# A change to a kernel

A Trainium2 kernel in raw Bass. Each change is traced through the code before it is run; then its result is given, and at the end why.

## The inputs

From the reference program:

~~~python
D_MODEL = 1024
BATCH = 1
SEQ = 256
DEPTH = 2
HEAD_DIM = 64
HEADS_A = 8
HEADS_B = 8
HEADS_C = 8
WIDTH = HEADS_A * HEAD_DIM
N_BRANCH = 3
ROPE_DIM = HEAD_DIM // 4
ROPE_THETA = 500000.0
MOBA_BLOCK = 256
MOBA_TOPK = 3
MOBA_Q_CHUNK = 32
IDX_HEADS = 8
IDX_DIM = 64
DSA_TOPK_MAX = 256
Q_BLOCK = 128
RMS_EPS = 1e-6
SECTION_SIZES = (
    WIDTH, WIDTH, WIDTH, WIDTH,
    WIDTH, WIDTH, WIDTH, WIDTH,
    WIDTH, WIDTH, WIDTH, WIDTH,
    IDX_HEADS * IDX_DIM, IDX_DIM, IDX_HEADS,
    HEADS_C,
    N_BRANCH * D_MODEL,
)
D_IN = sum(SECTION_SIZES)
SPLIT_POINTS = tuple(int(v) for v in np.cumsum(SECTION_SIZES)[:-1])
CTX_LEN = 256
GRID_W = 64
D_FF = 2816
N_MOD = 9
EPS = 1e-6
ROPE_BASE = 10000.0
MLA_HEADS = 8
MLA_NOPE = 64
MLA_ROPE = 32
MLA_V = 64
MLA_Q_LORA = 384
MLA_KV_LORA = 256
CONV_CH = 512
CONV_WIDTH = 31
GQA_HEADS = 8
GQA_KV_HEADS = 2
NA_HEADS = 8
WIN_H = 8
WIN_W = 16
EVEN_KV_COLS = MLA_KV_LORA + MLA_ROPE
EVEN_CONV_OFF = EVEN_KV_COLS + MLA_Q_LORA
def setup_inputs(seed=0):
    out = dict(first_inputs(seed))
    for name, value in second_inputs(seed + 1).items():
        if name != "x":
            out[name + "_2"] = value
    return out
def setup_inputs(seed=0):
    import zlib
    import numpy as np
    out = dict(_drawn_inputs(seed))
    spreads = {}
    factors = {'norm_gain': 3.953,
     'l0_mod_b_2': 3.499,
     'l0_ffn1_norm_2': 8.0,
     'l0_mix_norm_2': 8.0,
     'l0_mla_q_norm_2': 8.0,
     'l0_mla_w_uq_2': 3.094,
     'l0_mla_kv_norm_2': 8.0,
     'l0_mla_q_gain_2': 8.0,
     'l0_mla_k_gain_2': 8.0,
     'l0_conv_glu_b_2': 28.393,
     'l0_conv_dw_b_2': 27.893,
     'l0_conv_ln_g_2': 36.499,
     'l0_conv_ln_b_2': 41.616,
     'l0_ffn2_norm_2': 8.0,
     'l1_mod_b_2': 4.111,
     'l1_ffn1_norm_2': 8.0,
     'l1_mix_norm_2': 8.0,
     'l1_gqa_q_gain_2': 8.0,
     'l1_gqa_k_gain_2': 21.458,
     'l1_na_q_gain_2': 8.0,
     'l1_na_k_gain_2': 23.554,
     'l1_na_rpb_2': 64.0,
     'l1_ffn2_norm_2': 32.73}
    for name, (base, spread) in spreads.items():
        noise = np.random.default_rng([zlib.crc32(name.encode()), seed]).standard_normal(out[name].shape)
        drawn = base * np.exp(spread * noise) if base else spread * noise
        out[name] = __import__('jax').numpy.asarray(drawn.astype(out[name].dtype))
    for name, factor in factors.items():
        out[name] = (out[name] * factor).astype(out[name].dtype)
    return out
~~~

## The kernel

This version passes the check below. Parts that the changes do not touch are left out, as marked.

~~~python
from contextlib import ExitStack, contextmanager
import numpy as np
import concourse.bass as bass
from concourse import mybir
from concourse.alu_op_type import AluOpType as ALU
ACT = mybir.ActivationFunctionType
F32 = mybir.dt.float32
F32R = mybir.dt.float32r
AX_X = mybir.AxisListType.X
P = 128
D = 1024
KD = D // P
SEQ = 256
CTX = 256
TOK = SEQ + CTX
# ... lines 16 to 18 left out
WIDTH = HEADS * HD
KW = WIDTH // P
D_FF = 2816
KF = D_FF // P
KH = KF // 2
# ... lines 24 to 33 left out
SLOTS = 4
SLOT = KD * 256
BANKS = 8
ROTATING = 6
BANK = 512
PARTS = 4
# ... lines 40 to 55 left out
def fillers(nm):
# ... lines 57 to 60 left out
    if nm.startswith("b1"):
        l = int(nm[3])
        for j in range(12):
            out[j + 1].append(("merge", l, j))
    elif nm == "b2.0.att":
        for at, kind in ((1, "mean"), (2, "center"), (3, "square"), (4, "var"), (12, "root"), (13, "scale"), (14, "silu")):
            out[at].append((kind, 0, 0))
# ... lines 68 to 74 stand in the diff
            out[at].append(("split", 1, c))
    return out
def weight_plan():
    plan = []
# ... lines 79 to 92 left out
        for br in range(2):
# ... lines 94 to 96 left out
        for part in "qkvg":
# ... lines 98 to 100 left out
    for l in range(2):
# ... lines 102 to 116 left out
        fill(f"b2.{l}.att")
        plan += [(f"b2.{l}.out", 4, KD * 256)]
        if l == 0:
            mods("b2.0.n2")
        ffn(f"b2.{l}.ffn2")
# ... lines 122 to 128 stand in the diff
    for name, n in items:
        out[name] = (at, n)
        at += n
    return out, at
# ... lines 133 to 151 left out
    def __init__(self, before=None):
        self.before = before
# ... lines 154 to 160 left out
    def step(self, sem, label=None):
        n = self.count[sem.name] = self.count.get(sem.name, 0) + 1
        self.last = (sem.name, n, self.loop_name)
        for name in (label, self.next_label):
            if name is not None:
                assert name not in self.book.labels, name
                self.book.labels[name] = self.last
        self.next_label = None
        if self.loop_name is None:
            return n
        return self.turn * self.stride(self.loop_name, sem.name) + n
    def name_last(self, label):
        self.book.labels[label] = self.last
    def name_next(self, label):
        self.next_label = label
    def stride(self, loop, sem):
        return self.book.before.strides[loop, sem] if self.book.before else 1
    def at(self, label, shift=0, it=None):
        sem, n, loop = self.book.before.labels[label]
        if loop is None:
            return self.sems[sem], n
        stride = self.stride(loop, sem)
        if it is None and loop == self.loop_name:
            return self.sems[sem], self.turn * stride + (n + shift * stride)
        return self.sems[sem], n + (self.book.before.turns[loop] - 1 if it is None else it) * stride
    def new(self, label, shift=0, it=None):
        if self.book.before is None:
            return False
        sem, n, loop = self.book.before.labels[label]
        if self.loop_name is not None:
            return loop == self.loop_name or self.seen.get(sem, 0) < n
        value = self.at(label, shift, it)[1]
        if self.seen.get(sem, 0) >= value:
            return False
        self.seen[sem] = value
        return True
    @contextmanager
    def loop(self, engine, name, turns, first=0):
        before = dict(self.count)
# ... lines 200 to 210 left out
def program(nc, book, weights, d_const, d_param, d_x, d_ctx, d_bias, d_out):
    plan = weight_plan()
    stage_of, start = [], {}
# ... lines 214 to 217 left out
    chunks_of, piece_of, n_pieces = {}, {}, 0
# ... lines 219 to 223 left out
    with ExitStack() as ctx:
        def sb(name, shape):
            return ctx.enter_context(nc.sbuf_tensor(name, shape, F32))
        SLAB = 31880
        slab_at = (nc.sbuf_base + 63) // 64 * 64
# ... lines 229 to 235 left out
        h_hi, h_lo = (ffn_part(f"h_{n}", KD, TOK) for n in ("hi", "lo"))
        hidden_hi, hidden_lo = (ffn_part(f"hidden_{n}", KH, TOK) for n in ("hi", "lo"))
        w_hi, w_lo = (ffn_part(f"w_{n}", PARTS, KH * P) for n in ("hi", "lo"))
        ring_at = (nc.sbuf_base + 31) // 32 * 32
        wring = sb("wring", [P, SLOTS, SLOT])
        ring_lo = nc.alloc_sbuf_tensor_at("ring_lo", [P, SLOTS, SLOT], F32R, offset=ring_at)
# ... lines 242 to 253 left out
        AREAS = ((2 * KD * TOK, 2 * KD * TOK + 2 * KH * TOK), (2 * KD * TOK + 2 * KH * TOK + PARTS * KH * P, SLAB))
# ... lines 255 to 260 left out
        landed = [ctx.enter_context(nc.semaphore(f"weights_landed{i}")) for i in range(SLOTS)]
# ... lines 262 to 273 left out
        class Space:
            def __init__(self):
                self.at = [a for a, _ in AREAS]
            def take(self, *shape, area=0):
                n = int(np.prod(shape))
                v = slab[:, self.at[area]:self.at[area] + n]
                self.at[area] += n
                assert self.at[area] <= AREAS[area][1], (area, self.at)
                if len(shape) == 2:
                    v = v.rearrange("p (a b) -> p a b", a=shape[0])
                if len(shape) == 3:
                    v = v.rearrange("p (a b c) -> p a b c", a=shape[0], b=shape[1])
                return v
        def flat(v):
            return v.rearrange("p a b -> p (a b)")
        s1 = Space()
        qT = [s1.take(KW, SEQ) for _ in range(3)]
# ... lines 291 to 297 stand in the diff
        qiT = slab[:, probs_at:probs_at + KW * SEQ].rearrange("p (a b) -> p a b", a=KW)
        work = slab[:, probs_at + KW * SEQ:probs_at + KW * SEQ + 2 * BANK].rearrange("p (a b) -> p a b", a=2)
        more_gates = s1.take(4, SEQ, area=1)
# ... lines 301 to 306 stand in the diff
        fz = s1.take(4, 16, area=1)
        csT = s1.take(SEQ, area=1)
        cq = s1.take(QT, 8, area=1)
        top8 = s1.take(8, area=1)
# ... lines 311 to 347 left out
        def slot_of(c):
            return wring[:, c % SLOTS, :]
# ... lines 350 to 358 left out
        def units_of(kind):
            out = []
            if kind in ("moba", "dsa", "fox"):
                br = ("moba", "dsa", "fox").index(kind)
                for pair in range(4):
                    lanes = []
                    for half in range(2):
                        rows, hh = slice(HD * half, HD * half + HD), 2 * pair + half
                        lanes.append(dict(head=hh, rows=rows, mms=[
                            [(qT[br][rows, pair, 0:P], kT[br][rows, pair, 0:P])],
                            [(qT[br][rows, pair, P:SEQ], kT[br][rows, pair, :])]],
                            v=[vv[br][:, t, HD * hh:HD * hh + HD] for t in range(2)]))
# ... lines 371 to 377 stand in the diff
                return [(m_qn[rows, hh // 2, q], m_kn[rows, hh // 2, keys]),
                        (m_qr[a:a + 32, hh // 4, q], m_kr[a:a + 32, keys])]
            if kind == "mla_lat":
                for pair in range(4):
                    for q in range(QT):
                        out.append(dict(
# ... lines 384 to 388 left out
                            first=q == 0, last=q == 1, dst=(h_hi[:, pair, 0:SEQ], h_lo[:, pair, 0:SEQ]), gate=None))
            if kind == "mla_ctx":
                for pair in range(4):
                    out.append(dict(
# ... lines 393 to 398 left out
                        first=True, last=True, dst=(h_hi[:, pair, SEQ:TOK], h_lo[:, pair, SEQ:TOK]), gate=None))
            if kind in ("gqa", "na"):
                for j in range(4):
                    o = j + 4 * (kind == "na")
                    for q in range(QT):
# ... lines 404 to 411 left out
                        out.append(dict(
                            kind=kind, pair=j, q=q, lanes=lanes, blocks=[(0, TOK)], width=TOK,
                            av=[(i, slice(P * i, P * i + P), slice(P * q, P * q + P)) for i in range(4)],
                            first=q == 0, last=q == 1, dst=(h_hi[:, o, 0:SEQ], h_lo[:, o, 0:SEQ]), gate=None))
# ... lines 416 to 469 left out
        def piece_number(nm, half, i=0):
            return piece_of[start[f"{nm}_in0"][0]] + half * PIECES + i
        def tile_number(nm, half, t=0):
# ... lines 473 to 477 left out
        def raw_piece(c, i):
            if i < 2 * KH:
                return slot_of(c)[:, 0:KD * 256].rearrange("p (k n) -> p k n", n=256)[:, :, P * (i % 2):P * (i % 2) + P]
            return slot_of(c)[:, 0:KH * P].rearrange("p (k n) -> p k n", n=P)
        def part_piece(parts, q, i):
            n = KD if i < 2 * KH else KH
            return parts[:, q % PARTS, 0:n * P].rearrange("p (k n) -> p k n", n=P)
        def mixer_hi(q):
# ... lines 486 to 491 stand in the diff
            if nm in ("b1.0", "b1.1"):
# ... lines 493 to 499 stand in the diff
            E = Engine(book, sems)
            sp.dma_start(prm[:, :], d_param).then_inc(s_first, 16)
            sp.dma_start(cst[:, 0:EARLY], d_const[:, 0:EARLY]).then_inc(s_first, 16)
            for i in range(2):
                sp.dma_start(x[:, KH_X * i:KH_X * i + KH_X, 0:SEQ], d_x[:, KH_X * i:KH_X * i + KH_X, :]).then_inc(s_x, 16)
            for c, s in enumerate(stage_of):
                first = max(a for a in start[s] if a <= c)
# ... lines 507 to 512 left out
                if k >= lead + SLOTS:
                    if k > lead + SLOTS:
                        continue
                    with E.loop(sp, s, turns, first=1) as it:
                        for u in range(SLOTS):
                            if E.new(f"w{first + lead + u}", shift=-1):
                                sp.wait_ge(*E.at(f"w{first + lead + u}", shift=-1))
                            sp.dma_start(slot_of(first + lead + u)[:, 0:w],
                                         weights[s][bass.ds(it * SLOTS + (lead + u), 1), :, :].rearrange("a p w -> (a p) w"))\
                              .then_inc(landed[(first + lead + u) % SLOTS], 16)
# ... lines 523 to 527 left out
                sp.dma_start(slot_of(c)[:, 0:w], weights[s][base, :, :]).then_inc(landed[c % SLOTS], 16)
# ... lines 529 to 532 left out
                if s == "b2.1.in" and k == 4:
                    if E.new("b2.1.ffn1_out.x7"):
                        sp.wait_ge(*E.at("b2.1.ffn1_out.x7"))
                    for r in range(4):
                        for hh in range(HEADS):
                            q, part = divmod(r, 2)
# ... lines 539 to 546 left out
        def _(pe):
            E = Engine(book, sems)
            state = dict(c=0, bank=0, o=0, rotating=BANKS)
            occupant = {}
            def take(label, rotating=None, fixed=None):
                rotating = rotating or state["rotating"]
                b = state["bank"] % rotating if fixed is None else fixed
                if fixed is None:
                    state["bank"] = (b + 1) % rotating
                if b in occupant:
                    if E.new(occupant[b] + "'"):
                        pe.wait_ge(*E.at(occupant[b] + "'"))
                occupant[b] = label
                book.banks[label] = b
                return psum[:, b, :]
# ... lines 562 to 568 left out
            def features(nm, c, w, cols, rhs, N, tiles, first=0, rotating=None):
                per = BANK // N
                wv = w[:, 0:len(rhs) * cols].rearrange("p (k n) -> p k n", n=cols)
                for t in range(tiles):
                    if t % per == 0:
                        label = f"{nm}.{first + t // per}"
                        acc = take(label, rotating)
                    for k, (r, lab) in enumerate(rhs):
                        if t == 0 and lab:
                            if E.new(lab):
                                pe.wait_ge(*E.at(lab))
                        mm = product(acc[:, N * (t % per):N * (t % per) + N], wv[:, k, P * t:P * t + P], r, k, len(rhs))
                    if t % per == per - 1 or t == tiles - 1:
                        if t == tiles - 1 and c is not None:
                            E.name_next(f"w{c}")
                        mm.then_inc(projected, 1)
                        E.step(projected, label)
            def features3(nm, c, rhs, N, tiles, first=0, rotating=None, close=True):
                per = BANK // N
                lo = mixer_lo(c)
                for t in range(tiles):
                    q = piece_of[c] + t
                    if t % per == 0:
                        label = f"{nm}.{first + t // per}"
                        acc = take(label, rotating)
                    out = acc[:, N * (t % per):N * (t % per) + N]
                    pe.wait_ge(weights_split, q + 1)
                    for k, (r_hi, r_lo, ready) in enumerate(rhs):
                        if t == 0 and ready:
                            if E.new(ready):
                                pe.wait_ge(*E.at(ready))
                        nc.tensor.matmul(out, mixer_hi(q)[:, k, :], r_hi, start=(k == 0), stop=False)
                        nc.tensor.matmul(out, mixer_hi(q)[:, k, :], r_lo, start=False, stop=False)
                        mm = nc.tensor.matmul(out, lo[:, k, P * t:P * t + P], r_hi, start=False, stop=(k == len(rhs) - 1))
                    if t == tiles - 1 and close:
                        E.name_next(f"w{c}")
                    mm.then_inc(piece_multiplied, 1)
                    E.step(piece_multiplied, label if t % per == per - 1 or t == tiles - 1 else None)
            def tokens3(nm, c, lhs, halves, toks, first=0, close=True):
# ... lines 608 to 610 left out
                lo = mixer_lo(c)
                pe.wait_ge(weights_split, piece_of[c] + halves[-1] + 1)
                for i, t in enumerate(toks):
# ... lines 614 to 618 left out
                    last = close and i == len(toks) - 1
                    for k, (l_hi, l_lo, ready) in enumerate(lhs):
                        if ready:
                            if E.new(ready):
                                pe.wait_ge(*E.at(ready))
                        hi = w_hi[:, q % PARTS:q % PARTS + len(halves), P * k:P * k + P]
                        nc.tensor.matmul(out2, l_hi[:, P * t:P * t + P], hi, start=(k == 0), stop=False)
                        mm = nc.tensor.matmul(out2, l_lo[:, P * t:P * t + P], hi, start=False, stop=False)
                        if last and k == len(lhs) - 1 and len(halves) == 2:
                            mm.then_inc(piece_multiplied, 1)
# ... lines 629 to 631 left out
                    if last:
                        E.name_next(f"w{c}")
                        mm.then_inc(piece_multiplied, 1)
                        E.step(piece_multiplied, label)
# ... lines 636 to 641 stand in the diff
                wv = w[:, 0:len(lhs) * cols].rearrange("p (k n) -> p k n", n=cols)
                for t in range(ntok):
                    if t % per == 0:
                        label = f"{nm}.{first + t // per}"
# ... lines 646 to 835 left out
            def conv_sums(what):
                acc = take(f"b2.0.conv.{what}", ROTATING)
                for t in range(4):
                    ready = f"b2.0.conv.{'y' if what == 'mean' else 'sq'}{t}"
# ... lines 840 to 844 left out
            def conv_spread(what):
                acc = take(f"b2.0.conv.{what}", ROTATING)
                ready = "b2.0.conv.mean'" if what == "center" else "b2.0.conv.root"
# ... lines 848 to 892 left out
            def ffn(nm, nn, N):
# ... lines 894 to 930 left out
                for half in range(2):
# ... lines 932 to 957 left out
                    for o in range(KD):
# ... lines 959 to 963 left out
                        ready = [3 * (tile + k + 1) for k in range(KH)] if o == 0 else None
# ... lines 965 to 998 left out
            def rotate_pieces(nm):
                for H in head_norms(nm)[0]:
                    if H["rope"]:
                        N = H["rope"][2]
                        rotate(f"{H['name']}.r", H["view"][:, 0:N], "rot_pair", f"{H['name']}.n", N)
            pe.wait_ge(s_first, 32)
            for l in range(2):
# ... lines 1006 to 1009 left out
                def rotate_bank(br, i):
                    part, buf = (("q", qT[br]), ("k", kT[br]))[i // 2]
# ... lines 1012 to 1063 left out
                mm.then_inc(multiplied, 1)
                E.step(multiplied, f"{nm}.cs")
                branch_projections(2, "vg")
                attention(f"{nm}.att")
# ... lines 1068 to 1081 stand in the diff
            rhs = normed("b2.0.nm", TOK)
            state["rotating"] = 7
            for j in range(7):
                if j == 5:
# ... lines 1086 to 1096 left out
            def up_tile(label, view, wv, cols, rhs):
                acc = take(label)
                for k, (r, ready) in enumerate(rhs):
                    if E.new(ready):
                        pe.wait_ge(*E.at(ready))
# ... lines 1102 to 1139 left out
            for j in range(4):
                c, w = next_chunk()
                features3("b2.0.out", c, [(h_hi[:, k, :], h_lo[:, k, :], mixed_ready("b2.0", k)) for k in range(KD)],
                          TOK, 2, first=2 * j)
# ... lines 1144 to 1180 left out
            for j in range(4):
                c, w = next_chunk()
                features3("b2.1.out", c, [(h_hi[:, k, 0:SEQ], h_lo[:, k, 0:SEQ], mixed_ready("b2.1", k)) for k in range(KD)],
                          SEQ, 2, first=j)
# ... lines 1185 to 1188 left out
        def _(act):
# ... lines 1190 to 1195 left out
            def norm(nm, ahead=None):
                N = NORM_N[nm]
# ... lines 1198 to 1211 left out
            def context_squares():
                act.wait_ge(s_ctx, 16)
                for k in range(KD):
                    if k >= 4:
                        if E.new(f"context.c{k - 4}"):
                            act.wait_ge(*E.at(f"context.c{k - 4}"))
                    A(squares[:, k % 4, 0:CTX], x[:, k, SEQ:TOK], ACT.Square).then_inc(rooted, 1)
                    act.wait_ge(rooted, E.step(rooted, f"context.sq{k}"))
                A(rs[2 * GW:P, 0:P], bank("context.sum")[2 * GW:P, 0:P], ACT.Sqrt, scale=1.0 / D, bias=C("eps")[2 * GW:P, :]).then_inc(rooted, 1)
                act.wait_ge(rooted, E.step(rooted, "context.sum'"))
# ... lines 1222 to 1241 left out
                act.wait_ge(rooted, E.step(rooted, "joint.sum'"))
            def round_piece(c, i):
                q = piece_of[c] + i
# ... lines 1245 to 1250 stand in the diff
                    round_piece(c, i)
            def mixer_ahead(nm):
                return lambda i: round_piece(*piece_ahead(nm, i))
# ... lines 1254 to 1259 left out
            def modulate(nm, l, which, N, ahead):
# ... lines 1261 to 1265 left out
                for k in range(KD):
# ... lines 1267 to 1273 left out
                    A(h_hi[:, k, 0:N], squares[:, k % 4, 0:N], ACT.Copy).then_inc(shifted, 1)
                    act.wait_ge(shifted, E.step(shifted, f"{nm}.hi{k}"))
# ... lines 1276 to 1367 left out
            def ffn(nm, N, beside=None):
                def gate(half, i, turn=None):
# ... lines 1370 to 1436 left out
            for l in range(2):
# ... lines 1438 to 1466 left out
                for j in range(2):
                    lab = f"{nm}.qi{j}.0"
                    A(flat(qiT[:, 2 * j:2 * j + 2, :]), bank(lab), ACT.Copy).then_inc(copied, 1)
# ... lines 1470 to 1472 left out
                A(kiT, bank(lab, SEQ), ACT.Copy).then_inc(copied, 1)
                act.wait_ge(copied, E.step(copied, lab + "'"))
                lab = f"{nm}.wl.0"
                A(flat(wl), bank(lab, 32), ACT.Copy).then_inc(copied, 1)
# ... lines 1477 to 1484 left out
                for hh in range(HEADS):
                    if hh >= 2:
                        if E.new(f"{nm}.isc{hh - 2}"):
                            act.wait_ge(*E.at(f"{nm}.isc{hh - 2}"))
                    lab = f"{nm}.ix{hh}"
                    A(work[:, hh % 2, 0:CAUSAL], bank(lab, CAUSAL), ACT.Relu).then_inc(copied, 1)
# ... lines 1491 to 1496 stand in the diff
            rows_beside("b2.0.n1")
            ffn("b2.0.ffn1", TOK, "b2.0.n1")
            norm("b2.0.nm", mixer_ahead("b2.0.nm"))
            modulate("b2.0.nm", 0, 1, TOK, mixer_ahead("b2.0.nm"))
            rows_beside("b2.0.nm")
            projections = chunks_of["b2.0.in"]
            dst = [m_ckv[:, 0, :], m_ckv[:, 1, :], m_kr, m_cq[:, 0, :], m_cq[:, 1, :], m_cq[:, 2, :]]
            for i in range(6):
                lab = f"b2.0.in.{i}"
                A(dst[i], bank(lab), ACT.Copy).then_inc(copied, 1)
# ... lines 1507 to 1573 left out
            dst = [g_ck] + [g_nk[:, t, :] for t in range(4)]
# ... lines 1575 to 1648 left out
        def _(dve):
# ... lines 1650 to 1655 left out
            def norm(nm, gain=None, to=None, ahead=None, early=True):
                N = NORM_N[nm]
# ... lines 1658 to 1667 left out
            def joint_norm(nm, ahead):
# ... lines 1669 to 1692 left out
                for k in range(KD):
                    V.scalar_tensor_tensor(out=x[:, k, 0:SEQ], in0=x[:, k, 0:SEQ], scalar=R("final", k, 1), in1=scale,
                                           op0=ALU.mult, op1=ALU.mult).then_inc(normed, 1)
                    dve.wait_ge(normed, E.step(normed, "final.rs'" if k == KD - 1 else None))
            def scaled(nm, gain, to, ahead, early=True):
                N = NORM_N[nm]
                scale = psum[:, E.bank(f"{nm}.rs"), 0:N]
                for k in range(KD + 2):
# ... lines 1701 to 1703 left out
                    if k >= 2 and ahead:
                        plain = h_plain[:, k - 2, :] if gain is not None and to is None else squares[:, (k - 2) % 4, 0:N]
                        if E.new(f"{nm}.hi{k - 2}"):
                            dve.wait_ge(*E.at(f"{nm}.hi{k - 2}"))
                        V.tensor_tensor(h_lo[:, k - 2, 0:N], plain, h_hi[:, k - 2, 0:N].bitcast(F32), ALU.subtract).then_inc(normed, 1)
                        dve.wait_ge(normed, E.step(normed, f"{nm}.h{k - 2}"))
                    if k < KD:
                        if to == "joint":
                            V.scalar_tensor_tensor(out=squares[:, k % 4, 0:SEQ], in0=x[:, k, 0:SEQ], scalar=gain[:, k:k + 1],
                                                   in1=scale[:, 0:SEQ], op0=ALU.mult, op1=ALU.mult).then_inc(normed, 1)
                            E.step(normed)
                            V.tensor_tensor(squares[:, k % 4, SEQ:TOK], x[:, k, SEQ:TOK], scale[:, SEQ:TOK], ALU.mult).then_inc(normed, 1)
                            dve.wait_ge(normed, E.step(normed, f"{nm}.t{k}"))
                        elif gain is not None:
                            V.scalar_tensor_tensor(out=h_plain[:, k, :], in0=x[:, k, 0:N], scalar=gain[:, k:k + 1], in1=scale,
                                                   op0=ALU.mult, op1=ALU.mult).then_inc(normed, 1)
                            dve.wait_ge(normed, E.step(normed, f"{nm}.t{k}"))
                        else:
                            V.tensor_tensor(squares[:, k % 4, 0:N], x[:, k, 0:N], scale, ALU.mult).then_inc(normed, 1)
                            dve.wait_ge(normed, E.step(normed, f"{nm}.t{k}"))
                        if k == KD - 1:
# ... lines 1725 to 1730 stand in the diff
                E.step(weights_split)
            def split_chunk(c):
                for i in range(2):
                    split_piece(c, i)
# ... lines 1735 to 1744 left out
            def prepare(nm, l, which, gain):
                a = 24 * which + 8
                V.scalar_tensor_tensor(out=mscale[:, :, :].rearrange("p a b -> p (a b)"),
                                       in0=mods[:, l, a:a + 8, :].rearrange("p a b -> p (a b)"), scalar=1.0,
                                       in1=R(gain), op0=ALU.add, op1=ALU.mult).then_inc(scales_prepared, 1)
                dve.wait_ge(scales_prepared, E.step(scales_prepared, f"{nm}.mscale"))
            def rope(nm, view, cos, sin, lab, N):
# ... lines 1752 to 1755 left out
                V.tensor_tensor(b, b, sin, ALU.mult).then_inc(roped, 1)
                dve.wait_ge(roped, E.step(roped))
                V.tensor_tensor(view, view, cos, ALU.mult).then_inc(roped, 1)
# ... lines 1759 to 1761 left out
            def attention(nm):
# ... lines 1763 to 1765 left out
                for t in range(n + 3):
                    if t < n:
                        u = units[t]
                        G, st = len(u["blocks"]), stat[:, t % 4, :]
                        for i, lane in enumerate(u["lanes"]):
# ... lines 1771 to 1785 left out
                            if u["kind"] == "na":
                                V.tensor_tensor(S[:, 0:SEQ], S[:, 0:SEQ], g_bias[:, 2 * lane["head"] + u["q"], :], ALU.add).then_inc(probs_ready, 1)
                                dve.wait_ge(probs_ready, E.step(probs_ready))
                            for g, (a, w) in enumerate(u["blocks"]):
                                at = G * i + g
                                V.tensor_reduce(st[:, at:at + 1], S[:, a:a + w], AX_X, ALU.max, negate=True).then_inc(probs_ready, 1)
                                dve.wait_ge(probs_ready, E.step(probs_ready, f"{nm}.mx{t}.{i}" if g == G - 1 else None))
# ... lines 1793 to 1795 left out
                    if 1 <= t <= n:
# ... lines 1797 to 1801 left out
                        V.reciprocal(st[:, 8:8 + 2 * G], st[:, 4:4 + 2 * G]).then_inc(probs_ready, 1)
                        dve.wait_ge(probs_ready, E.step(probs_ready))
                        for i in range(2):
                            for g, (a, w) in enumerate(u["blocks"]):
                                pv, at = probs[:, v % 3, BANK * i + a:BANK * i + a + w], 8 + G * i + g
                                V.tensor_scalar(pv, pv, st[:, at:at + 1], None, ALU.mult).then_inc(probs_ready, 1)
                                dve.wait_ge(probs_ready, E.step(probs_ready, f"{nm}.p{v}.{i}" if g == G - 1 else None))
# ... lines 1809 to 1813 left out
                    if t >= 3:
                        v = t - 3
                        u = units[v]
                        if u["first"]:
                            state["ol"] = f"{nm}.O{v}"
# ... lines 1819 to 1831 stand in the diff
                i, k = divmod(n, TAPS)
                out = m_yc[:, i, :].rearrange("p (g s) -> p g s", g=2)
                src, wk = m_y[:, i, :, k:k + SEQ], R("dw_w", TAPS * i + k, 1)
                if k == 0:
                    V.tensor_scalar(out, src, wk, R("dw_b", i, 1), ALU.mult, ALU.add).then_inc(tap_added, 1)
# ... lines 1837 to 1840 left out
            def split_weights(nm, half, i, turn=None):
# ... lines 1842 to 1844 left out
                if turn is None:
                    dve.wait_ge(weights_rounded, q + 1)
                else:
                    dve.wait_ge(weights_rounded, turn * 8 + (q + 1))
                V.tensor_tensor(part_piece(w_lo, q, i), raw_piece(c, i), part_piece(w_hi, q, i).bitcast(F32),
                                ALU.subtract).then_inc(weights_split, 1)
                E.step(weights_split, f"w{c}" if i >= 2 * KH or i % 2 else None)
            def ffn(nm, l, N, which):
                a = 24 * which + 16
                V.tensor_scalar(mscale[:, :, :].rearrange("p a b -> p (a b)"),
                                mods[:, l, a:a + 8, :].rearrange("p a b -> p (a b)"), 0.5, None, ALU.mult).then_inc(scales_prepared, 1)
                dve.wait_ge(scales_prepared, E.step(scales_prepared))
                def hidden(half, i, turn=None):
# ... lines 1858 to 1861 left out
                    if turn is None:
                        dve.wait_ge(gated, m + 1)
                        dve.wait_ge(piece_multiplied, q + 1)
                        hi, lo = hidden_hi[:, t, 0:N], hidden_lo[:, t, 0:N]
                        ahead = 0
                    else:
                        dve.wait_ge(gated, turn * SLOTS + (m + 1))
                        dve.wait_ge(piece_multiplied, turn * 8 + (q + 1))
                        hi, lo = (v[:, bass.ds(turn * SLOTS + t, 1), 0:N].rearrange("p a b -> p (a b)")
# ... lines 1871 to 1948 left out
            for l in range(2):
# ... lines 1950 to 1952 left out
                def rope_bank(br, i):
                    part, buf = (("q", qT[br]), ("k", kT[br]))[i // 2]
# ... lines 1955 to 1991 left out
                for hh in range(HEADS):
# ... lines 1993 to 1996 left out
                    for q in range(QT):
# ... lines 1998 to 2000 left out
                        last = f"{nm}.isc{hh}" if q == 1 else None
# ... lines 2002 to 2019 left out
                V.tensor_scalar(dsa_mask, isc, TAKEN / 2, -BLOCKED, ALU.is_le, ALU.mult).then_inc(combined, 1)
# ... lines 2021 to 2027 left out
                for a in (0, HD):
                    V.tensor_scalar(csT[a:a + 8, :], b[a:a + 8, 0:SEQ], -1.0, None, ALU.mult).then_inc(combined, 1)
# ... lines 2030 to 2033 left out
                for n in range(3):
                    for j in range(2):
                        for i in range(2):
# ... lines 2037 to 2041 left out
                            mg, gt = merged[:, k:k + 2, :], gates((KD * n + k) // 2)
                            b = b.rearrange("p (a b) -> p a b", a=2)
                            V.scalar_tensor_tensor(out=mg if n == 0 else gt, in0=gt, scalar=1.0, in1=b,
                                                   op0=ALU.add, op1=ALU.mult).then_inc(combined, 1)
                            dve.wait_ge(combined, E.step(combined, lab + "'"))
# ... lines 2047 to 2052 stand in the diff
                    V.scalar_tensor_tensor(out=xv, in0=bank(lab).rearrange("p (a b) -> p a b", a=2), scalar=0.5, in1=xv,
                                           op0=ALU.mult, op1=ALU.add).then_inc(combined, 1)
# ... lines 2055 to 2060 stand in the diff
            ffn("b2.0.ffn1", 0, TOK, 0)
            add_mod_bias(0, 12, 24)
            prepare("b2.0.nm", 0, 1, "b2.0.mix_norm")
            norm("b2.0.nm", ahead=mixer_ahead("b2.0.nm"), early=False)
            projections = chunks_of["b2.0.in"]
# ... lines 2066 to 2069 left out
            def glu(t):
# ... lines 2071 to 2073 left out
                V.tensor_tensor(m_y[:, t, :, PAD:PAD + SEQ], m_ca[:, t, :].rearrange("p (g s) -> p g s", g=2),
                                m_gate[:, t, :].rearrange("p (g s) -> p g s", g=2), ALU.mult).then_inc(combined, 1)
                dve.wait_ge(combined, E.step(combined, f"b2.0.conv.glu{t}"))
            V.tensor_scalar(R("q_gain_n", 0, 2), R("q_gain_n", 0, 2), 96 ** -0.5, None, ALU.mult).then_inc(combined, 1)
# ... lines 2078 to 2157 left out
def chunked(w, cols):
    k, n = w.shape[0] // P, w.shape[1] // cols
    return np.ascontiguousarray(w.reshape(k, P, n, cols).transpose(2, 1, 0, 3)).reshape(n, P, k * cols)
# ... lines 2161 to 2208 left out
    return np.concatenate([out[n] for n in CONST], 1)
def lay_out(I):
    W = {}
    for l in range(2):
        w = I["w_in"][l]
        for br in range(3):
            for i, part in enumerate("qkvg"):
                a = WIDTH * (4 * br + i)
                W[f"b1.{l}.{part}{br}"] = chunked(w[:, a:a + WIDTH], 256)
        W[f"b1.{l}.qi"] = chunked(w[:, 6144:6656], 256)
# ... lines 2219 to 2225 stand in the diff
        for f in ("ffn1", "ffn2"):
            w2 = g(f + "_w_in").reshape(D, 2, KF, P).transpose(0, 2, 1, 3).reshape(D, 2 * D_FF)
            W[f"b2.{l}.{f}_in0"], W[f"b2.{l}.{f}_in1"] = np.split(chunked(w2, 256), 2)
            for half in range(2):
                W[f"b2.{l}.{f}_out{half}"] = chunked(g(f + "_w_out")[KH * P * half:KH * P * (half + 1)], P)
# ... lines 2231 to 2280 left out
def kernel(**inputs):
    import concourse.bacc as bacc
    from concourse.bass_utils import run_bass_kernel_spmd
    W, arrays = lay_out({n: np.asarray(v) for n, v in inputs.items()})
# ... lines 2285 to 2294 left out
~~~

## The check

Each version is built for the chip and then run in the instruction-level simulator with its race detector on. The run must end, and the outputs must be finite and agree with the reference within bounds. A version can fail by a data race, a semaphore race, a deadlock, NaN or inf, wrong values, a read of memory that it has not written, or a refusal by the build. The simulator fills memory that was never written with NaN and refuses most reads of bytes that still belong to an earlier tile.

## Change 1, to the kernel above

~~~diff
--- before.py
+++ after.py
@@ -68,7 +68,7 @@
         for at, c in ((12, 0), (13, 1)):
             out[at].append(("split", 0, c))
     if nm.startswith("b1"):
-        for c in range(1, 12):
+        for c in range(1, 14):
             out[c].append(("split", l, c))
     if nm == "b2.1.att":
         for at, c in ((2, 0), (4, 1)):
@@ -122,7 +122,7 @@
     return plan
 def split_stage(s):
     return ".ffn" in s or s in ("b2.0.in", "b2.0.out", "b2.1.in", "b2.1.out") or s[0:3] == "b1." and s[5:] in (
-        "merge",) + tuple(f"{part}{br}" for part in "qkvg" for br in range(3))
+        "merge", "branch", "out") + tuple(f"{part}{br}" for part in "qkvg" for br in range(3))
 LOOPED = {s: (n % SLOTS, n // SLOTS) for s, n, _ in weight_plan() if "_in" in s}
 def columns(items):
     at, out = 0, {}
@@ -291,7 +291,11 @@
         kT = [s1.take(KW, SEQ) for _ in range(3)]
         values_at = s1.at[0]
         vv = [s1.take(QT, WIDTH) for _ in range(3)]
-        gg = [s1.take(KW, SEQ, area=i // 2) for i in range(3)]
+        gates_at = []
+        gg = []
+        for i in range(3):
+            gates_at.append(s1.at[i // 2])
+            gg.append(s1.take(KW, SEQ, area=i // 2))
         probs_at = s1.at[1]
         probs1 = s1.take(3, 2 * BANK, area=1)
         probsT1 = flat(squares[:, :, :]).rearrange("p (a b) -> p a b", a=2)
@@ -301,6 +305,15 @@
         kiT = s1.take(SEQ, area=1)
         merged = slab[:, values_at:values_at + KD * SEQ].rearrange("p (a b) -> p a b", a=KD)
         oT = gg
+        def rounded(name, at, *shape):
+            return nc.alloc_sbuf_tensor_at(name, [P] + list(shape), F32R, offset=slab_at + 4 * at)
+        keys_at = AREAS[0][0] + 3 * KW * SEQ
+        heads_lo = [rounded(f"heads_lo{i}", at, KW, SEQ) for i, at in enumerate(gates_at)]
+        heads_hi2 = rounded("heads_hi2", keys_at + KW * SEQ, KW, SEQ)
+        merged_lo = rounded("merged_lo", values_at, KD, SEQ)
+        merged_hi = [rounded("merged_hi0", values_at + KD * SEQ, KW, SEQ), rounded("merged_hi1", keys_at + 2 * KW * SEQ, KW, SEQ)]
+        def heads_hi(br, pair):
+            return heads_hi2[:, pair, :] if br == 2 else h_hi[:, 4 * br + pair, SEQ:TOK]
         isc = s1.take(CAUSAL, area=1)
         dsa_mask = s1.take(CAUSAL, area=1)
         wl = s1.take(QT, 16, area=1)
@@ -371,7 +384,8 @@
                     out.append(dict(
                         kind=kind, lanes=lanes, blocks=[(0, P), (P, SEQ)], width=CAUSAL,
                         av=[(0, slice(0, SEQ), slice(0, SEQ)), (1, slice(SEQ, CAUSAL), slice(P, SEQ))],
-                        first=True, last=True, dst=oT[br][:, pair, :], gate=gg[br][:, pair, :]))
+                        first=True, last=True, dst=(oT[br][:, pair, :], heads_hi(br, pair), heads_lo[br][:, pair, :]),
+                        gate=gg[br][:, pair, :]))
             def mla_parts(hh, q, keys):
                 rows = slice(HD * (hh % 2), HD * (hh % 2) + HD)
                 a = 32 * (0, 2, 1, 3)[hh % 4]
@@ -486,6 +500,10 @@
             return w_hi[:, q % PARTS, 0:KD * P].rearrange("p (k n) -> p k n", n=P)
         def mixer_lo(c):
             return ring_lo[:, c % SLOTS, :].rearrange("p (k n) -> p k n", n=256)
+        def branch_part(c, i):
+            return slice(KW * 256 * i, KW * 256 * i + KW * 256)
+        def last_chunks(l):
+            return chunks_of[f"b1.{l}.branch"] + chunks_of[f"b1.{l}.out"]
         def branch_chunks(l):
             return [c for br in range(3) for part in "qkvg" for c in chunks_of[f"b1.{l}.{part}{br}"]] + chunks_of[f"b1.{l}.merge"]
         def piece_ahead(nm, i):
@@ -493,7 +511,7 @@
                 return branch_chunks(int(nm[3]))[i // 2], i % 2
             return chunks_of[nm.replace(".nm", ".in")][i // 2], i % 2
         def attended_split(nm, l, c):
-            return (chunks_of[f"b1.{l}.merge"] if nm.startswith("b1") else chunks_of[nm.replace("att", "out")])[c]
+            return (chunks_of[f"b1.{l}.merge"] + last_chunks(l)[0:2] if nm.startswith("b1") else chunks_of[nm.replace("att", "out")])[c]
         block = ctx.enter_context(nc.Block())
         @block.sync
         def _(sp):
@@ -636,6 +654,26 @@
                     elif i % per == per - 1 or i == len(toks) - 1:
                         mm.then_inc(projected, 1)
                         E.step(projected, label)
+            def branch_features(nm, c, rhs):
+                for i in range(2):
+                    q = piece_of[c] + i
+                    label = f"{nm}.{i}"
+                    acc = take(label)
+                    hi = w_hi[:, q % PARTS, 0:KW * 256].rearrange("p (k n) -> p k n", n=256)
+                    lo = ring_lo[:, c % SLOTS, branch_part(c, i)].rearrange("p (k n) -> p k n", n=256)
+                    pe.wait_ge(weights_split, q + 1)
+                    for t in range(2):
+                        out, cols = acc[:, SEQ * t:SEQ * t + SEQ], slice(P * t, P * t + P)
+                        for k, (r_hi, r_lo, ready) in enumerate(rhs):
+                            if E.new(ready):
+                                pe.wait_ge(*E.at(ready))
+                            nc.tensor.matmul(out, hi[:, k, cols], r_hi, start=(k == 0), stop=False)
+                            nc.tensor.matmul(out, hi[:, k, cols], r_lo, start=False, stop=False)
+                            mm = nc.tensor.matmul(out, lo[:, k, cols], r_hi, start=False, stop=(k == KW - 1))
+                    if i == 1:
+                        E.name_next(f"w{c}")
+                    mm.then_inc(piece_multiplied, 1)
+                    E.step(piece_multiplied, label)
             def tokens(nm, c, w, cols, a, b, lhs, ntok, first=0, close=True):
                 n = b - a
                 per = BANK // n
@@ -1068,14 +1106,15 @@
                 for n in range(3):
                     for j in range(2):
                         c, w = next_chunk()
-                        features(f"{nm}.y{n}{j}", c, w, 512, [(oT[n][:, k, :], f"{nm}.att.o{4 * n + k}") for k in range(KW)],
-                                 SEQ, 4)
+                        branch_features(f"{nm}.y{n}{j}", c, [(heads_hi(n, k), heads_lo[n][:, k, :], f"{nm}.att.o{4 * n + k}")
+                                                             for k in range(KW)])
                 for j in range(4):
                     c, w = next_chunk()
                     if l == 1:
                         for k in (2 * j, 2 * j + 1):
                             context_sums(k)
-                    features(f"{nm}.out{j}", c, w, 256, [(merged[:, k, :], f"{nm}.mg{k // 2}") for k in range(KD)], SEQ, 2)
+                    features3(f"{nm}.out{j}", c, [(merged_hi[k // KW][:, k % KW, :], merged_lo[:, k, :], f"{nm}.ml{k // 2}")
+                                                  for k in range(KD)], SEQ, 2)
             joint_norm("b2.0.n1")
             ffn("b2.0.ffn1", "b2.0.n1", TOK)
             norm("b2.0.nm")
@@ -1245,6 +1284,9 @@
                 act.wait_ge(landed[c % SLOTS], 16 * (c // SLOTS + 1))
                 if q >= PARTS:
                     act.wait_ge(piece_multiplied, q - PARTS + 1)
+                if ".branch" in stage_of[c]:
+                    A(w_hi[:, q % PARTS, 0:KW * 256], slot_of(c)[:, branch_part(c, i)], ACT.Copy).then_inc(weights_rounded, 1)
+                    return
                 A(mixer_hi(q), slot_of(c).rearrange("p (k n) -> p k n", n=256)[:, :, P * i:P * i + P], ACT.Copy).then_inc(weights_rounded, 1)
             def round_chunk(c):
                 for i in range(2):
@@ -1491,6 +1533,18 @@
                     act.wait_ge(copied, E.step(copied, lab + "'"))
                 copy_branch(2, "kvg")
                 attention(f"{nm}.att")
+                last = last_chunks(l)
+                for m in range(2, 10):
+                    if 6 <= m:
+                        for n in ((0, 1), (2, 3), (), ())[m - 6]:
+                            if E.new(f"{nm}.mg{n}"):
+                                act.wait_ge(*E.at(f"{nm}.mg{n}"))
+                            A(merged_hi[n // 2][:, 2 * (n % 2):2 * (n % 2) + 2, :], merged[:, 2 * n:2 * n + 2, :], ACT.Copy).then_inc(copied, 1)
+                            act.wait_ge(copied, E.step(copied, f"{nm}.mh{n}"))
+                            if m < 8:
+                                round_piece(last[m], n % 2)
+                    if not 6 <= m < 8:
+                        round_chunk(last[m])
             context_squares()
             joint_norm(ffn_ahead("b2.0.ffn1"))
             modulate("b2.0.n1", 0, 0, TOK, ffn_ahead("b2.0.ffn1"))
@@ -1725,6 +1779,12 @@
                             E.name_last(f"{nm}.rs'")
             def split_piece(c, i):
                 q = piece_of[c] + i
+                if ".branch" in stage_of[c]:
+                    dve.wait_ge(weights_rounded, q + 1)
+                    V.tensor_tensor(ring_lo[:, c % SLOTS, branch_part(c, i)], slot_of(c)[:, branch_part(c, i)],
+                                    w_hi[:, q % PARTS, 0:KW * 256].bitcast(F32), ALU.subtract).then_inc(weights_split, 1)
+                    E.step(weights_split)
+                    return
                 raw = slot_of(c).rearrange("p (k n) -> p k n", n=256)[:, :, P * i:P * i + P]
                 dve.wait_ge(weights_rounded, q + 1)
                 V.tensor_tensor(mixer_lo(c)[:, :, P * i:P * i + P], raw, mixer_hi(q).bitcast(F32), ALU.subtract).then_inc(weights_split, 1)
@@ -1819,13 +1879,19 @@
                         if u["last"]:
                             o = bank(state["ol"], SEQ)
                             if u["gate"] is not None:
-                                V.tensor_tensor(u["dst"], o, u["gate"], ALU.mult).then_inc(probs_ready, 1)
+                                raw, hi, lo = u["dst"]
+                                V.tensor_tensor(raw, o, u["gate"], ALU.mult).then_inc(probs_ready, 1)
+                                dve.wait_ge(probs_ready, E.step(probs_ready, state["ol"] + "'"))
+                                V.tensor_copy(hi, raw).then_inc(probs_ready, 1)
+                                dve.wait_ge(probs_ready, E.step(probs_ready))
+                                V.tensor_tensor(lo, raw, hi.bitcast(F32), ALU.subtract).then_inc(probs_ready, 1)
+                                dve.wait_ge(probs_ready, E.step(probs_ready))
                             else:
                                 hi, lo = u["dst"]
                                 V.tensor_copy(hi, o).then_inc(probs_ready, 1)
                                 dve.wait_ge(probs_ready, E.step(probs_ready))
                                 V.tensor_tensor(lo, o, hi.bitcast(F32), ALU.subtract).then_inc(probs_ready, 1)
-                            dve.wait_ge(probs_ready, E.step(probs_ready, state["ol"] + "'"))
+                                dve.wait_ge(probs_ready, E.step(probs_ready, state["ol"] + "'"))
                             E.name_last(f"{nm}.o{v}")
             state = {}
             def tap(n):
@@ -2047,6 +2113,14 @@
                             if n:
                                 V.tensor_tensor(mg, mg, gt, ALU.add).then_inc(combined, 1)
                                 dve.wait_ge(combined, E.step(combined, f"{nm}.mg{k // 2}" if n == 2 else None))
+                            if n == 2:
+                                if E.new(f"{nm}.mh{k // 2}"):
+                                    dve.wait_ge(*E.at(f"{nm}.mh{k // 2}"))
+                                V.tensor_tensor(merged_lo[:, k:k + 2, :], mg, merged_hi[k // KW][:, k % KW:k % KW + 2, :].bitcast(F32),
+                                                ALU.subtract).then_inc(combined, 1)
+                                E.step(combined, f"{nm}.ml{k // 2}")
+                            if 2 * n + j < 6:
+                                split_piece(last_chunks(l)[2 * n + j + 2], i)
                 for j in range(4):
                     lab = f"{nm}.out{j}.0"
                     xv = x[:, 2 * j:2 * j + 2, 0:SEQ]
@@ -2055,6 +2129,8 @@
                     dve.wait_ge(combined, E.step(combined, lab + "'"))
                     for k in (2 * j, 2 * j + 1):
                         E.name_last(f"{nm}.out.x{k}")
+                    if j < 2:
+                        split_chunk(last_chunks(l)[8 + j])
             add_mod_bias(0, 0, 12)
             prepare("b2.0.n1", 0, 0, "b2.0.ffn1_norm")
             joint_norm("b2.0.n1", ffn_ahead("b2.0.ffn1"))
@@ -2219,7 +2295,8 @@
         ki = w[:, 6656:6720]
         W[f"b1.{l}.misc"] = chunked(np.concatenate([ki, ki, w[:, 6720:6736]], 1), 144)
         W[f"b1.{l}.merge"] = chunked(w[:, 6736:], 256)
-        W[f"b1.{l}.branch"] = np.concatenate([chunked(I["w_branch"][l, n], 512) for n in range(3)])
+        W[f"b1.{l}.branch"] = np.concatenate([chunked(I["w_branch"][l, n], 256) for n in range(3)]).reshape(6, 2, P, KW * 256)\
+            .transpose(0, 2, 1, 3).reshape(6, P, KW * 512)
         W[f"b1.{l}.out"] = chunked(I["w_out"][l], 256)
         g = lambda n: I[f"l{l}_{n}_2"]
         W[f"mod{l}"] = chunked(g("mod_w"), 256)
~~~

### Trace

1. The diff, hunk by hunk.
- `fillers`: b1 attention gets splits for c = 1..13.
- `split_stage`: `branch` and `out` of b1 become split stages and so get pieces and `weights_rounded`/`weights_split`/`piece_multiplied` counts.
- `gates_at` records the offsets of `gg`.
- New F32R views over slab: `heads_lo`, `heads_hi2`, `merged_lo`, `merged_hi`; `heads_hi` also uses `h_hi[:, :, SEQ:TOK]`.
- `units_of`: `dst` becomes a triple.
- `branch_part`, `last_chunks` and a longer `attended_split`.
- PE: new `branch_features`; the y and out products use it and `features3`.
- ACT: a branch form in `round_piece`; a loop over m = 2..9 after attention.
- DVE: a branch form in `split_piece`; three operations per gated pair of heads; `ml` and splits in the merge; splits in the out loop.
- Host: the branch weights are laid out again.

2. Addresses, in words. KW = 4, KD = 8, KH = 11, so `AREAS` is (8192, 19456) and (25088, 31880). `qT` is 8192..11264, `kT` 11264..14336, and `values_at` = 14336 with `vv` to 17408. `gates_at` = 17408, 18432, 25088. `keys_at` = 8192 + 3072 = 11264, so `heads_hi2` is 12288..13312 (`kT[1]`), `merged_hi[1]` is 13312..14336 (`kT[2]`), `merged_hi[0]` is 16384..17408 (`vv[2]`), and `merged_lo` lies exactly on `merged`. No space is added. The addresses of `gates(...)` are in lines left out, so a clash with these views cannot be excluded there.

3. Does DVE overwrite `kT[1]` while PE still needs it? `heads_hi2` is first written when v = 8, at t = 11, after DVE has taken the maxima of the scores of units 4..7. Those scores were the readers of `kT[1]`. The line `V.tensor_reduce(st[:, at:at + 1], S[:, a:a + w], ...)` is behind them on DVE, so this closes.

4. In-place heads. `V.tensor_tensor(raw, o, u["gate"], ...)` writes `gg`; `hi` is copied to another buffer; `lo = raw - hi` is written over `raw` at the same positions. Each has a wait between it and the next, as the VectorE page of the Trainium skill asks for a same-engine read after write. `E.name_last(f"{nm}.o{v}")` then names the `lo` step, so PE waits for all three.

5. Host layout. Each `chunked(..., 256)` gives (4, P, 1024); three give 12, paired as (6, P, 2048). Chunk 2n + j, piece i therefore holds columns 256(2j + i). `branch_part` cuts [1024i, 1024i + 1024), matching `hi` and `lo` with n = 256. Row k = 4j + 2i + t. The values agree. A `w_hi` part has 1408 words and 1024 are used. Every matmul operand is F32R.

6. Fillers. Merge chunk 11 is split at step 11; last[0] at 12; last[1] at 13. `b2.0.att`, which also has 12 units, already uses at = 13 and 14. Rounding last[1] needs merge chunk 11 multiplied, at step 12. The lag is the same as for earlier chunks, so this closes.

7. Piece counts on PE. `branch_features` increments `piece_multiplied` once per piece, and `features3` once per tile, two per chunk. Rounding piece q waits for `q - PARTS + 1`, that is, the same piece of the chunk two earlier. The count of pieces per chunk is set in left-out lines 219 to 223; two for these stages is what the new code needs.

8. Branch phase. ACT m = 2..5 rounds last[2..5], each waiting for y chunks 0..3. PE's y10 needs the split of last[2], which DVE issues at n = 0, j = 0 after y00. PE reaches y00 and y01 with last[0] and last[1] already split. No cycle.

9. Merge end. At n = 2, j = 0, i = 0, DVE makes mg0, waits mh0, writes ml0, then calls `split_piece(last[6], 0)`. ACT at m = 6 waits mg0, writes mh0, then rounds last[6] piece 0, which needs last[4] piece 0, already multiplied for y20.0. The orders mg0, mg1, mg2, mg3 and pieces 6.0, 6.1, 7.0, 7.1 agree on both engines. This closes.

10. Out phase, l = 0. ACT m = 8 calls `round_chunk(last[8])`. Its first piece waits for piece 0 of last[6], which is out0. PE issues out0 once the ml labels and the split of last[6] exist; both do by step 9. m = 9 waits for out1. DVE splits last[8] after out0 and last[9] after out1. Layer 0 proceeds.

11. Out phase, l = 1. Does something else stand on PE in front of out0? The loop reads `if l == 1: for k in (2 * j, 2 * j + 1): context_sums(k)` before `features3(f"{nm}.out{j}", ...)`. So at j = 0, PE runs `context_sums(0)` and `context_sums(1)` before out0.
Who makes their operand? ACT does, in `context_squares`: `A(squares[:, k % 4, 0:CTX], x[:, k, SEQ:TOK], ACT.Square)`, labelled `context.sq{k}`. ACT reuses a square only after `context.c{k - 4}`, so PE is the consumer. The body of `context_sums` is left out, but a sum of squares must wait for `context.sq0`, or it would read `squares` unordered.

12. When does ACT reach `context_squares()`? That call stands at the outer indentation, after `for l in range(2)`. The new m loop is inside that body, so for l = 1 ACT runs m = 2..9 first. At m = 8, `act.wait_ge(piece_multiplied, q - PARTS + 1)` with PARTS = 4 asks for the first out0 piece.
- ACT waits in m = 8 for out0's first product.
- PE waits in `context_sums(0)` for `context.sq0`, queued before out0.
- ACT issues `context.sq0` only after m = 9.
Could another increment fill the count? `piece_multiplied` rises one per piece in order, and pieces 6.0 and 6.1 come only from `features3` of out0. The PSUM page of the Trainium skill gives ACT a strict FIFO queue, and PE's matmuls run in program order, so neither can step past its wait.

13. Can DVE break the cycle? At j = 0 it waits for out0.0 and splits last[8] only afterwards. It increments neither semaphore. Before the change nothing on ACT between attention and `context_squares()` waited for out0, since `out` was not a split stage; the printed code shows no such wait there.

14. Weighing. The cycle in steps 11 and 12 holds on every schedule, in layer l = 1, before any output is stored. The places of `gates(...)` remain unseen and are only a possible lesser fault. The forecast is a deadlock between ACT's rounding of last[8] and PE's context sums. The one reservation is that the body of `context_sums` is not printed.

Verdict before the run: it deadlocks (chance of passing: 5 in 100).

### Result

The version deadlocked.

~~~text
DeadlockException: Deadlock detected!
simulate(): machine quiescent with 35 timeline(s) still parked — deadlock:
  core 0 I-17469: parked on SemWait { wait: SyncWait { sync_type: semaphore, id: 104, ant_name: Some("piece_multiplied"), wait_mode: sem_ge_imm, wait_value: Some(177), wait_reg: None }, receive_overhead_ns: 8 }
  core 0 I-20105: parked on SemWait { wait: SyncWait { sync_type: semaphore, id: 109, ant_name: Some("ffn_added"), wait_mode: sem_ge_imm, wait_value: Some(32), wait_reg: None }, receive_overhead_ns: 35 }
[cut]
~~~

## Trying a fix

Step 12 found this cycle: `piece_multiplied` at 177 is piece 180, `last[8]`'s first, less `PARTS`, plus 1, needing layer 1's first out0 product. The `ffn_added` wait is likely downstream; the rest is cut. PE must issue the out products before `context_sums`.

~~~diff
--- before.py
+++ after.py
@@ -1111,9 +1111,9 @@
                 for j in range(4):
                     c, w = next_chunk()
-                    if l == 1:
-                        for k in (2 * j, 2 * j + 1):
-                            context_sums(k)
                     features3(f"{nm}.out{j}", c, [(merged_hi[k // KW][:, k % KW, :], merged_lo[:, k, :], f"{nm}.ml{k // 2}")
                                                   for k in range(KD)], SEQ, 2)
+                if l == 1:
+                    for k in range(KD):
+                        context_sums(k)
             joint_norm("b2.0.n1")
             ffn("b2.0.ffn1", "b2.0.n1", TOK)
~~~

All four out products now stand before the sums, so ACT finishes m = 8 and 9 and reaches `context_squares`; PE then consumes the squares in order, before `joint_norm`. Moving a sum only behind its own out product would leave m = 9 waiting for out1. PSUM bank rotation may shift, though `take` still waits for occupants. The unseen `context_sums` body and `gates` places, and later stages never reached, leave the remaining risk. Chance of passing: 80 in 100.

The patched version passed the check.

The pass bears out the cycle and the new order on PE: all four out products, then the eight sums. The wait that holds PE stands in the left-out body of `context_sums`; the two runs show that these calls held up the out products, but the line itself is not read here. The patched version was not run on a chip. The patch cures the fault and keeps the whole change. It gives up only the placing of layer 1's context sums between the out products.

## Why change 1 failed

The rule is that each engine issues its stream in order, and a wait can be met only by work that is not queued behind it. Before the change `out` was not a split stage, so the printed code shows no wait for out0 on ACT between attention and `context_squares()`. A chip would likely hang too: the waits are in the instructions, and the PSUM page gives ACT a strict FIFO.

The trace in hindsight. The forecast was right, and steps 11 and 12 decided it. The count in the message supports two pieces per chunk, which step 7 could only assume, since the count is set in left-out lines. Step 11 inferred the wait inside `context_sums`, whose body is left out; the runs bear it out. Step 2's doubt about `gates(...)` is settled for the checker: the patched version keeps the same views and passes. Step 14's "before any output is stored" rests on left-out lines.

To carry over. When a change adds a wait for another engine's product to a queue, list what stands before that product on the producing engine and check that none of it needs, directly or through another engine, work queued behind the new wait, in each layer, since a condition such as `l == 1` can close a cycle in one only.
